# A change to a kernel

A Trainium2 kernel in Tile. Each change is traced through the code before it is run; then its result is given, and at the end why.

## The inputs

From the reference program:

~~~python
D_MODEL = 1024
BATCH = 1
SEQ = 1024
DEPTH = 1
HEAD_DIM = 64
N_HEADS_A = 8
N_HEADS_B = 8
N_HEADS = N_HEADS_A + N_HEADS_B
D_A = N_HEADS_A * HEAD_DIM
D_B = N_HEADS_B * HEAD_DIM
D_MIX = D_A + D_B
N_IDX_HEADS = 4
IDX_DIM = 64
TOPK_MAX = 256
DIL_PATTERNS = ((128, 1), (512, 4), (2048, 16))
BLOCK = 128
N_BUCKETS = 32
MAX_DISTANCE = 128
EPS = 1e-6
SPLITS = (D_A, D_A, D_A, D_A, N_IDX_HEADS * IDX_DIM, IDX_DIM, N_IDX_HEADS, D_B, D_B, D_B, D_B)
D_IN = sum(SPLITS)
kernel_name = "hybrid_dsa_dilated_parallel_heads"
_drawn_inputs = setup_inputs
def setup_inputs(seed: int = 0) -> dict:
    key = jax.random.key(seed)
    ks = jax.random.split(key, 9)
    x = jax.random.normal(ks[0], (BATCH, SEQ, D_MODEL), jnp.float32)
    norm_gain = 1.0 + 0.02 * jax.random.normal(ks[1], (DEPTH, D_MODEL), jnp.float32)
    w_in = jax.random.normal(ks[2], (DEPTH, D_MODEL, D_IN), jnp.float32) * D_MODEL ** -0.5
    w_out = jax.random.normal(ks[3], (DEPTH, D_MIX, D_MODEL), jnp.float32) * D_MIX ** -0.5
    rel_bias = 0.1 * jax.random.normal(ks[4], (N_BUCKETS, N_HEADS), jnp.float32)
    q_norm_a = 1.0 + 0.02 * jax.random.normal(ks[5], (DEPTH, HEAD_DIM), jnp.float32)
    k_norm_a = 1.0 + 0.02 * jax.random.normal(ks[6], (DEPTH, HEAD_DIM), jnp.float32)
    q_norm_b = 1.0 + 0.02 * jax.random.normal(ks[7], (DEPTH, HEAD_DIM), jnp.float32)
    k_norm_b = 1.0 + 0.02 * jax.random.normal(ks[8], (DEPTH, HEAD_DIM), jnp.float32)
    return {"x": x, "norm_gain": norm_gain, "w_in": w_in, "w_out": w_out, "rel_bias": rel_bias,
            "q_norm_a": q_norm_a, "k_norm_a": k_norm_a, "q_norm_b": q_norm_b, "k_norm_b": k_norm_b}
def setup_inputs(seed=0):
    import zlib
    import numpy as np
    out = dict(_drawn_inputs(seed))
    spreads = {}
    factors = {'norm_gain': 8.0,
     'rel_bias': 8.0,
     'q_norm_a': 8.0,
     'k_norm_a': 8.0,
     'q_norm_b': 8.0,
     'k_norm_b': 8.0}
    for name, (base, spread) in spreads.items():
        noise = np.random.default_rng([zlib.crc32(name.encode()), seed]).standard_normal(out[name].shape)
        drawn = base * np.exp(spread * noise) if base else spread * noise
        out[name] = __import__('jax').numpy.asarray(drawn.astype(out[name].dtype))
    for name, factor in factors.items():
        out[name] = (out[name] * factor).astype(out[name].dtype)
    return out
~~~

## The kernel

This version passes the check below.

~~~python
import math
from contextlib import ExitStack
import numpy as np
import concourse.bass as bass
import concourse.tile as tile
from concourse import mybir
from concourse._compat import with_exitstack
F32 = mybir.dt.float32
F32R = mybir.dt.float32r
BF16 = mybir.dt.bfloat16
I16 = mybir.dt.int16
I32 = mybir.dt.int32
U16 = mybir.dt.uint16
AF = mybir.ActivationFunctionType
OP = mybir.AluOpType
AX = mybir.AxisListType
S = 1024
D = 1024
P = 128
NB = S // P
KT = D // P
HD = 64
NPAIR = 8
TOPK = 256
EPS = 1e-6
NEG = -1e30
FILL = -3e38
IDXC = 324
ROWL = 1152
ORDER = [4, 5, 6, 7, 0, 1, 2, 3]
CFG = dict(
    w=9, raw=3, praw=2, kst=3, q=4, v=5, g=5, qT=2, T=2, L=6, pt=2, s=2, proj=2, ptp=2, o=1, tr=1,
    qhl=1, kb=1, f2=3, wpos=0, kdel=(7.5, 13, 16), gw=(7, 8, 7, 8, 8, 8, 9, 9), goff=5, lead=2, late=6,
    outa=3, sq=0.4, qt=0.9, sel=((0, [2, 3], -8, 34), (0, [4, 5, 6], -6, 29), (1, [7], -4, 30)),
    as_=0.5, ab=0.5, at=0.3, gpos=0.7, ahead=1, c0=4, ik=0.3, iq=0.3, is_=0.4,
)
@with_exitstack
def kernel_body(ctx: ExitStack, tc: tile.TileContext, xT, x, w_idx, w_pair, w_out, gain,
                       rel_bias, onehot, lnn, qna, kna, qnb, knb, out):
    nc = tc.nc
    PSUM = bass.MemoryType.PSUM
    cp = ctx.enter_context(tc.tile_pool(name="const", bufs=1))
    sm = ctx.enter_context(tc.tile_pool(name="small", bufs=4))
    xp = ctx.enter_context(tc.tile_pool(name="xT", bufs=1))
    wp = ctx.enter_context(tc.tile_pool(name="w", bufs=1))
    ps = ctx.enter_context(tc.tile_pool(name="ps", bufs=1, space=PSUM))
    dr = ctx.enter_context(tc.tile_pool(name="dr", bufs=1, space=bass.MemoryType.DRAM))
    def f32(ap):
        return ap.bitcast(F32)
    rg = ctx.enter_context(tc.tile_pool(name="rings", bufs=1, side="right"))
    left = ExitStack()
    p1 = left.enter_context(tc.tile_pool(name="p1", bufs=1))
    marks = []
    now = [0.0]
    def mark(ins):
        marks.append((now[0], ins))
    def pace(ins):
        old = [m for m in marks if m[0] <= now[0] - CFG["ahead"]]
        if old:
            tc.add_manual_dep(ins.ins, old[-1][1].ins.name,
                              mybir.DependencyInfo(mybir.DependencyClass.NoSync, mybir.DependencyReason.DATA),
                              reason="pace")
    def load_w_kt(src, eng=None):
        hi = wp.tile([P, 512], F32R, name="wh", tag="wh", bufs=CFG["w"])
        lo = wp.tile([P, 512], F32R, name="wl", tag="wl", bufs=CFG["w"])
        raw = wp.tile([P, 512], F32, name="raw", tag="raw", bufs=CFG["raw"])
        nc.sync.dma_start(raw, src)
        nc.scalar.copy(hi, raw)
        (eng or nc.gpsimd).tensor_tensor(lo, raw, f32(hi), OP.subtract)
        return hi, lo
    turn = [0]
    def stage(shape):
        turn[0] ^= 1
        return wp.tile(shape, F32, name="stage", tag=("wl", "wh")[turn[0]], bufs=CFG["w"])
    def load_wi_kt(src):
        raw = stage([P, IDXC])
        nc.sync.dma_start(raw, src)
        return raw
    def split_wi_kt(kt):
        raw = Wi[kt]
        hi = p1.tile([P, IDXC], F32R, name="wih", tag="wih", bufs=KT)
        lo = p1.tile([P, IDXC], F32R, name="wil", tag="wil", bufs=KT)
        nc.scalar.copy(hi, raw)
        (nc.vector if kt % 2 else nc.gpsimd).tensor_tensor(lo, raw, f32(hi), OP.subtract)
        Wi[kt] = hi, lo
    gt = cp.tile([P, KT], F32, name="gt")
    nc.sync.dma_start(gt, gain)
    Wi = []
    Wi.append(load_wi_kt(w_idx[0]))
    jp = p1.tile([P, P], F32, name="jp", tag="jp", bufs=1)
    nc.gpsimd.iota(jp, pattern=[[1, P]], base=0, channel_multiplier=-1, allow_small_or_imprecise_dtypes=True)
    identr = cp.tile([P, P], F32R, name="identr")
    nc.vector.tensor_scalar(identr, jp, 0.0, None, op0=OP.is_equal)
    identf = f32(identr)
    mhalf = cp.tile([P, 8], F32, name="mhalf")
    nc.vector.memset(mhalf, -0.5)
    rr = cp.tile([P, NB], F32, name="rr")
    sc = {i: cp.tile([P, (i + 1) * P], F32, name=f"sc{i}") for i in range(2, NB)}
    xh, xl, xtok, xraw = {}, {}, {}, {}
    def load_x(tb):
        xraw[tb] = [stage([P, 4, P]) for j in range(2)]
        for j in range(2):
            n = 2 if tb == 0 and j == 0 else 4
            for a in range(0, 4, n):
                nc.sync.dma_start(xraw[tb][j][:, a:a + n, :], xT[tb, :, 4 * j + a:4 * j + a + n, :])
    def load_tok(tb):
        xtok[tb] = [stage([P, 512]) for j in range(2)]
        for j in range(2):
            nc.sync.dma_start(xtok[tb][j], x[tb * P:(tb + 1) * P, 512 * j:512 * j + 512])
    def split_x(tb, j):
        if j == 0:
            xh[tb] = xp.tile([P, KT, P], F32R, name=f"xh{tb}", tag=f"xh{tb}", bufs=1)
            xl[tb] = xp.tile([P, KT, P], F32R, name=f"xl{tb}", tag=f"xl{tb}", bufs=1)
        n = 2 if tb == 0 and j == 0 else 4
        for a in range(0, 4, n):
            js = slice(4 * j + a, 4 * j + a + n)
            h, l, raw = xh[tb][:, js, :], xl[tb][:, js, :], xraw[tb][j][:, a:a + n, :]
            nc.vector.tensor_tensor(raw, raw, gt[:, js].unsqueeze(2).to_broadcast([P, n, P]), OP.mult)
            nc.scalar.copy(h, raw)
            nc.gpsimd.tensor_tensor(l, raw, f32(h), OP.subtract)
    def row_scale(tb):
        m2 = sm.tile([P, 2], F32, name="m2", tag="m2")
        for j, xt in enumerate(xtok[tb]):
            nc.scalar.activation(xt, xt, AF.Square, accum_out=m2[:, j:j + 1])
        ms = sm.tile([P, 1], F32, name="ms", tag="ms")
        nc.vector.tensor_tensor(ms, m2[:, 0:1], m2[:, 1:2], OP.add)
        nc.vector.tensor_scalar(ms, ms, 1.0 / D, EPS, OP.mult, OP.add)
        nc.gpsimd.tensor_tensor(rr[:, tb:tb + 1], ms, mhalf[:, 0:1], OP.pow)
    def dup_hi(t, h):
        return t.rearrange("p h (a d) -> p h a d", d=HD)[:, :h, 0:3:2, :]
    kist = p1.tile([P, S], F32R, name="kist", tag="kist", bufs=1)
    ihl = {}
    def indexer_proj(tb, W):
        st = {}
        def group(kt):
            if kt == 0:
                st["pp"] = ps.tile([P, 512], F32, name="pi", tag="ptp", bufs=CFG["ptp"])
            pp = st["pp"][:, :IDXC]
            hi, lo = W[kt]
            nc.tensor.matmul(pp, xh[tb][:, kt, :], hi, start=(kt == 0), stop=False)
            nc.tensor.matmul(pp, xh[tb][:, kt, :], lo, start=False, stop=False)
            nc.tensor.matmul(pp, xl[tb][:, kt, :], hi, start=False, stop=(kt == KT - 1))
        def finish():
            pp = st["pp"]
            r = rr[:, tb:tb + 1]
            hl = p1.tile([P, 5, 192], F32R, name="ihl", tag="ihl", bufs=2)
            src = pp[:, :320].rearrange("p (h d) -> p h d", d=64)
            nc.scalar.activation(dup_hi(hl, 5), src.unsqueeze(2).to_broadcast([P, 5, 2, HD]), AF.Copy, scale=r)
            nc.vector.scalar_tensor_tensor(hl[:, :, 64:128], src, r, f32(hl[:, :, 0:64]), OP.mult, OP.subtract)
            wv = sm.tile([P, 4], F32, name="wv", tag="wv")
            nc.vector.tensor_scalar(wv, pp[:, 320:324], r, 1.0 / 16.0, OP.mult, OP.mult)
            ihl[tb] = hl, wv
        return [((j + 0.5) / KT, lambda j=j: group(j)) for j in range(KT)] + [(1.0, finish)]
    def indexer_score(tb):
        hl, wv = ihl[tb]
        qs = {}
        def kpart():
            pk = ps.tile([P, 512], F32R, name="pk", tag="o", bufs=CFG["o"])
            nc.tensor.transpose(pk[:, 0:P], hl[:, 4, 0:P], identr)
            nc.scalar.copy(kist[:, tb * P:(tb + 1) * P], f32(pk[:, 0:P]))
        def qpart(g):
            pq = ps.tile([P, 512], F32R, name="pq", tag="o", bufs=CFG["o"])
            for j in range(2):
                t = hl[:, 2 * g + j, :]
                nc.tensor.transpose(pq[:, (2 * j) * P:(2 * j + 1) * P], t[:, 0:128], identr)
                nc.tensor.transpose(pq[:, (2 * j + 1) * P:(2 * j + 2) * P], t[:, 64:192], identr)
            qt = p1.tile([P, 2, 2, P], F32R, name="qit", tag="qit", bufs=2)
            nc.scalar.copy(qt.rearrange("p a b c -> p (a b c)"), f32(pq))
            qs[g] = qt
        def part(c0, h):
            w = min(512, (tb + 1) * P - c0)
            acc = sc[tb][:, c0:c0 + w]
            qt = qs[h // 2]
            sp = ps.tile([P, 512], F32, name="sp", tag="s", bufs=CFG["s"])
            nc.tensor.matmul(sp[:, :w], qt[:, h % 2, 0, :], kist[:, c0:c0 + w], start=True, stop=False)
            nc.tensor.matmul(sp[:, :w], qt[:, h % 2, 1, :], kist[:, c0:c0 + w], start=False, stop=True)
            if h == 0:
                nc.vector.tensor_scalar(acc, sp[:, :w], 0.0, wv[:, 0:1], OP.max, OP.mult)
            else:
                rl = wp.tile([P, 512], F32, name="rl", tag="raw", bufs=CFG["raw"])
                nc.scalar.activation(rl[:, :w], sp[:, :w], AF.Relu)
                nc.vector.scalar_tensor_tensor(acc, rl[:, :w], wv[:, h:h + 1], acc, OP.mult, OP.add)
        def mask():
            dg = sc[tb][:, tb * P:(tb + 1) * P]
            nc.gpsimd.affine_select(dg, dg, pattern=[[-1, P]], compare_op=OP.is_ge, fill=FILL, base=0, channel_multiplier=1)
        ev = [(CFG["ik"], kpart)]
        if tb >= 2:
            ev += [(CFG["iq"], lambda: qpart(0)), (CFG["iq"] + 0.1, lambda: qpart(1))]
            parts = [(c0, h) for h in range(4) for c0 in range(0, (tb + 1) * P, 512)]
            a = CFG["is_"]
            ev += [(a + (0.98 - a) * (j + 0.3) / len(parts), lambda c0=c0, h=h: part(c0, h)) for j, (c0, h) in enumerate(parts)]
            ev.append((0.99, mask))
        return ev
    def select_mask(i, t, need):
        w = (i + 1) * P
        s = sc[i]
        e, c = scratch(BF16), scratch(I16)
        nc.vector.tensor_scalar(e[:, :w], s, t, None, OP.is_equal)
        nc.vector.tensor_tensor_scan(c[:, :w], e[:, :w], e[:, :w], 0.0, OP.add, OP.add)
        nc.vector.scalar_tensor_tensor(e[:, :w], c[:, :w], need, e[:, :w], OP.is_gt, OP.mult)
        nc.vector.scalar_tensor_tensor(s, s, t, e[:, :w], OP.is_lt, OP.max)
        nc.vector.tensor_scalar(s, s, NEG, None, OP.mult)
    def selector(blocks):
        n = len(blocks)
        thr = cp.tile([P, n], I32, name=f"thr{blocks[0]}")
        cnt = cp.tile([P, n], F32, name=f"cnt{blocks[0]}")
        rej = cp.tile([P, n], I32, name=f"rej{blocks[0]}")
        need = cp.tile([P, n], F32, name=f"need{blocks[0]}")
        def count(j, op, scalar):
            w = (blocks[j] + 1) * P
            nc.vector.tensor_scalar(junk(w), sc[blocks[j]], scalar, None, op, OP.add, accum_out=cnt[:, j:j + 1])
        def update(b):
            if b == 31:
                nc.vector.tensor_scalar(rej, cnt, float(TOPK), -1.0, OP.is_lt, OP.mult)
                nc.vector.tensor_scalar(thr, rej, 1 << 30, None, OP.bitwise_xor)
                return
            nc.vector.tensor_scalar(rej, cnt, float(TOPK), float(1 << b), OP.is_lt, OP.mult)
            if b > 0:
                nc.vector.scalar_tensor_tensor(thr, rej, 1 << (b - 1), thr, OP.bitwise_xor, OP.bitwise_xor)
            else:
                nc.vector.tensor_tensor(thr, rej, thr, OP.bitwise_xor)
        steps = []
        for b in range(31, -1, -1):
            for j in range(n):
                steps.append(lambda j=j, b=b: count(j, OP.is_ge, 0.0 if b == 31 else f32(thr[:, j:j + 1])))
            steps.append(lambda b=b: update(b))
        for j in range(n):
            steps.append(lambda j=j: count(j, OP.is_gt, f32(thr[:, j:j + 1])))
        steps.append(lambda: nc.vector.tensor_scalar(need, cnt, -2.0, 2.0 * TOPK, OP.mult, OP.add))
        for j in range(n):
            steps.append(lambda j=j: select_mask(blocks[j], f32(thr[:, j:j + 1]), need[:, j:j + 1]))
        return steps
    def act_selector(i):
        w = (i + 1) * P
        key = sc[i].bitcast(I32)
        hi = sc[i].bitcast(I16).rearrange("p (n t) -> p n t", t=2)[:, :, 1]
        lo = sc[i].bitcast(U16).rearrange("p (n t) -> p n t", t=2)[:, :, 0]
        bias = cp.tile([P, 1], F32, name=f"abias{i}")
        sgn = cp.tile([P, 1], F32, name=f"asgn{i}")
        rej = cp.tile([P, 1], F32, name=f"arej{i}")
        thr = cp.tile([P, 1], F32, name=f"athr{i}")
        need = cp.tile([P, 1], F32, name=f"aneed{i}")
        def order(c0):
            c1 = min(c0 + 512, w)
            nc.vector.tensor_scalar(sc[i][:, c0:c1], sc[i][:, c0:c1], 0.0, None, OP.add)
            m = scratch(I32)[:, :c1 - c0]
            nc.vector.tensor_scalar(m, key[:, c0:c1], 31, 0x7FFFFFFF, OP.arith_shift_right, OP.bitwise_and)
            nc.vector.tensor_tensor(key[:, c0:c1], key[:, c0:c1], m, OP.bitwise_xor)
        def start(first):
            nc.vector.memset(bias, first)
        def count(src):
            jk = scratch(BF16)
            nc.scalar.activation(jk[:, :w], src, AF.Sign, bias=bias, accum_out=sgn)
        def update(b):
            nc.vector.tensor_scalar(rej, sgn, float(2 * TOPK - w), float(1 << b), OP.is_lt, OP.mult)
            if b:
                nc.vector.scalar_tensor_tensor(bias, bias, -float(1 << (b - 1)), rej, OP.add, OP.add)
            else:
                nc.vector.scalar_tensor_tensor(thr, bias, -0.5, rej, OP.add, OP.add)
        def join(c0):
            c1 = min(c0 + 512, w)
            m = scratch(F32)[:, :c1 - c0]
            nc.vector.tensor_scalar(m, hi[:, c0:c1], thr, 65536.0, OP.add, OP.mult)
            nc.vector.tensor_tensor(sc[i][:, c0:c1], m, lo[:, c0:c1], OP.add)
        def over():
            nc.vector.tensor_scalar(thr, thr, -1.0, None, OP.mult)
            nc.vector.tensor_scalar(junk(w), sc[i], thr, None, OP.is_gt, OP.add, accum_out=sgn)
            nc.vector.tensor_scalar(need, sgn, -2.0, 2.0 * TOPK, OP.mult, OP.add)
        steps = [lambda c0=c0: order(c0) for c0 in range(0, w, 512)]
        for half in range(2):
            steps.append(lambda half=half: start(-32767.5 if half else 0.5))
            for b in range(15, -1, -1):
                steps.append(lambda half=half: count(sc[i] if half else hi))
                steps.append(lambda b=b: update(b))
            if half == 0:
                steps += [lambda c0=c0: join(c0) for c0 in range(0, w, 512)]
        steps += [over, lambda: select_mask(i, thr, need)]
        return steps
    rowd = dr.tile([16, ROWL], F32, name="rowd")
    rowt = {}
    def load_rows():
        rowt["rb"] = cp.tile([32, 16], F32, name="rb")
        nc.sync.dma_start(rowt["rb"], rel_bias)
        negr = p1.tile([16, P], F32, name="negr", tag="jp", bufs=1)
        nc.vector.memset(negr, NEG)
        nc.sync.dma_start(rowd[:, S:S + P], negr)
        for c in range(2):
            oh = rg.tile([32, 512], F32, name="oh", tag="praw", bufs=CFG["praw"])
            nc.sync.dma_start(oh, onehot[:, 512 * c:512 * c + 512])
            ln = stage([16, 512])
            nc.sync.dma_start(ln, lnn[:, 512 * c:512 * c + 512])
            rowt[c] = oh, ln
    def build_rows(c):
        oh, ln = rowt[c]
        pb = ps.tile([P, 512], F32, name="pb", tag="proj", bufs=CFG["proj"])
        nc.tensor.matmul(pb[:16, :], rowt["rb"], oh, start=True, stop=True)
        nc.vector.tensor_tensor(ln, ln, pb[:16, :], OP.add)
        nc.sync.dma_start(rowd[:, 512 * c:512 * c + 512], ln)
    def load_T(head):
        t = sb.tile([P, S], F32, name="T", tag="T", bufs=CFG["T"])
        sk = dr.tile([P, ROWL + 1], F32, name=f"skew{head}")
        row = rowd[head:head + 1, :]
        nc.sync.dma_start(sk[:, :ROWL], bass.AP(tensor=row.tensor, offset=row.offset, ap=[[0, P], [1, ROWL]]))
        base = sk[0:1, 127:128]
        nc.sync.dma_start(t, bass.AP(tensor=base.tensor, offset=base.offset, ap=[[ROWL, P], [1, S]]))
        return t
    gk = {}
    def head_gains():
        for nm, a, b in (("a", qna, kna), ("b", qnb, knb)):
            ga = p1.tile([P, HD], F32, name=f"gq{nm}", tag="gq", bufs=1)
            gb = cp.tile([P, HD], F32, name=f"gk{nm}")
            nc.sync.dma_start(ga, bass.AP(tensor=a.tensor, offset=a.offset, ap=[[0, P], [1, HD]]))
            nc.sync.dma_start(gb, bass.AP(tensor=b.tensor, offset=b.offset, ap=[[0, P], [1, HD]]))
            nc.vector.scalar_tensor_tensor(gb, gb, HD ** -0.5, ga, OP.mult, OP.mult)
            gk[nm] = gb
    class Pair:
        pass
    def make_pair(i):
        p = Pair()
        p.i, p.n = i, ORDER[i]
        p.is_a = p.n < 4
        p.eng = nc.vector if i >= CFG["late"] else nc.gpsimd
        p.q, p.v, p.g, p.k, p.W, p.T, p.hl = {}, {}, {}, {}, {}, {}, {}
        p.duo = [{} for _ in range(NB // 2)]
        return p
    class Item:
        pass
    def proj_item(p, tb):
        it = Item()
        st = {}
        duo, j = p.duo[tb // 2], tb % 2
        def group(kt):
            if kt == 0:
                st["pp"] = ps.tile([P, 512], F32, name="pp", tag="proj", bufs=CFG["proj"])
            pp = st["pp"]
            hi, lo = p.W[kt]
            pace(nc.tensor.matmul(pp, xh[tb][:, kt, :], hi, start=(kt == 0), stop=False))
            nc.tensor.matmul(pp, xh[tb][:, kt, :], lo, start=False, stop=False)
            nc.tensor.matmul(pp, xl[tb][:, kt, :], hi, start=False, stop=(kt == KT - 1))
        def finish():
            if j == 1:
                duo["raw"] = rg.tile([P, 2, 8, HD], F32, name="praw", tag="praw", bufs=CFG["praw"])
            raw = duo["raw"]
            nc.scalar.activation(raw[:, j].rearrange("p h d -> p (h d)"), st["pp"], AF.Copy, scale=rr[:, tb:tb + 1])
            if j == 1:
                return
            sq = rg.tile([P, 2, 4, HD], F32, name="sq", tag="sq", bufs=1)
            nc.scalar.activation(sq, raw[:, :, :4, :], AF.Square)
            ss = sm.tile([P, 8], F32, name="ss", tag="ss")
            nc.vector.tensor_reduce(ss, sq.rearrange("p b h d -> p (b h) d"), AX.X, OP.add)
            nc.vector.tensor_scalar(ss, ss, 1.0 / HD, EPS, OP.mult, OP.add)
            mu = sm.tile([P, 2, 4], F32, name="mu", tag="mu")
            nc.gpsimd.tensor_tensor(mu.rearrange("p b h -> p (b h)"), ss, mhalf, OP.pow)
            v = rg.tile([P, 2, 4, HD], F32R, name="v", tag="v", bufs=CFG["v"])
            nc.scalar.copy(v[:, :, 0:4:3, :], raw[:, :, 4:6, :])
            p.eng.tensor_tensor(v[:, :, 1:3, :], raw[:, :, 4:6, :], f32(v[:, :, 0:4:3, :]), OP.subtract)
            p.v[tb // 2] = v
            th = rg.tile([P, 2, 2, HD], F32, name="th", tag="sq", bufs=1)
            nc.scalar.activation(th, raw[:, :, 6:8, :], AF.Tanh, scale=0.5)
            g = rg.tile([P, 2, 2, HD], F32, name="g", tag="g", bufs=CFG["g"])
            nc.vector.scalar_tensor_tensor(g.rearrange("p b h d -> p b (h d)"), th.rearrange("p b h d -> p b (h d)"), 1.0,
                                           raw[:, :, 6:8, :].rearrange("p b h d -> p b (h d)"), OP.add, OP.mult)
            p.g[tb // 2] = g
            kk = raw[:, :, 2:4, :]
            gb = gk["a" if p.is_a else "b"]
            p.eng.tensor_tensor(kk, kk, gb.unsqueeze(1).unsqueeze(1).to_broadcast([P, 2, 2, HD]), OP.mult)
            duo["mu"] = mu
        def finish2():
            if j == 1:
                return
            raw, mu = duo["raw"], duo["mu"]
            kk = raw[:, :, 2:4, :]
            p.eng.tensor_tensor(kk, kk, mu[:, :, 2:4].unsqueeze(3).to_broadcast([P, 2, 2, HD]), OP.mult)
            k = rg.tile([P, 2, 2, P], F32R, name="k", tag="ktok", bufs=CFG["kb"])
            nc.scalar.copy(k[:, :, :, 0:64], kk)
            p.eng.tensor_tensor(k[:, :, :, 64:128], kk, f32(k[:, :, :, 0:64]), OP.subtract)
            duo["k"] = k
            q = rg.tile([P, 2, 2, HD], F32, name="q", tag="q", bufs=CFG["q"])
            p.eng.tensor_tensor(q, raw[:, :, 0:2, :], mu[:, :, 0:2].unsqueeze(3).to_broadcast([P, 2, 2, HD]), OP.mult)
            p.q[tb // 2] = q
        def later():
            if j == 1:
                return
            pk = ps.tile([P, 2, 2, P], F32R, name="pk", tag="tr", bufs=CFG["tr"])
            for b in range(2):
                for h in range(2):
                    nc.tensor.transpose(pk[:, h, b, :], duo["k"][:, b, h, :], identr)
            s, o = tb // 4, (tb % 4) * P
            if s not in p.k:
                p.k[s] = rg.tile([P, 2, 512], F32R, name="kst", tag="kst", bufs=CFG["kst"])
            nc.scalar.copy(p.k[s][:, :, o:o + 2 * P], f32(pk.rearrange("p h b t -> p h (b t)")))
        it.groups = [lambda kt=kt: group(kt) for kt in range(KT)]
        def weight(kt):
            if kt not in p.W:
                p.W[kt] = load_w_kt(w_pair[p.n, kt], nc.vector if p.i >= CFG["late"] and kt % 2 else None)
        it.finish, it.finish2, it.later = finish, finish2, later
        it.tb = tb
        it.pre = lambda: None
        it.weights = [lambda kt=kt: weight(kt) for kt in range(KT)] if tb == NB - 1 else []
        return it
    mixh_d = dr.tile([NB, P, NPAIR, P], F32, name="mixh_d")
    mixl_d = dr.tile([NB, P, NPAIR, P], F32, name="mixl_d")
    class Unit:
        pass
    def chunks_of(qb):
        return list(range(0, (qb + 1) * P, 512))
    def split_q(p, s):
        q = p.q[s].rearrange("p b h d -> p (b h) d")
        hl = sb.tile([P, 4, 192], F32R, name="qhl", tag="qhl", bufs=CFG["qhl"])
        nc.scalar.copy(dup_hi(hl, 4), q.unsqueeze(2).to_broadcast([P, 4, 2, HD]))
        p.eng.tensor_tensor(hl[:, :, 64:128], q, f32(hl[:, :, 0:64]), OP.subtract)
        p.hl[2 * s] = p.hl[2 * s + 1] = hl
    def transpose_q(p, s):
        hl = p.hl[2 * s]
        for qb in (2 * s + 1, 2 * s):
            pq = ps.tile([P, 512], F32R, name="pq", tag="tr", bufs=CFG["tr"])
            for h in range(2):
                t = hl[:, 2 * (qb % 2) + h, :]
                nc.tensor.transpose(pq[:, (2 * h) * P:(2 * h + 1) * P], t[:, 0:128], identr)
                nc.tensor.transpose(pq[:, (2 * h + 1) * P:(2 * h + 2) * P], t[:, 64:192], identr)
            qt = sb.tile([P, 2, 2, P], F32R, name="qt", tag="qT", bufs=CFG["qT"])
            nc.scalar.copy(qt.rearrange("p a b c -> p (a b c)"), f32(pq))
            p.hl[qb] = qt
    class Block:
        pass
    def make_unit(p, s, h, blk):
        u = Unit()
        u.p, u.s, u.h, u.blk = p, s, h, blk
        L, mns = {}, {}
        def scores(qb, ci, last):
            nk = (qb + 1) * P
            col0 = S - P - P * qb
            c0 = 512 * ci
            w = min(512, nk - c0)
            if qb not in mns:
                mns[qb] = [sm.tile([P, 2], F32, name="mn", tag="mn"), 0]
            mn, done = mns[qb]
            sp = ps.tile([P, 512], F32, name="sp", tag="s", bufs=CFG["s"])
            qt = p.hl[qb]
            kk = p.k[ci][:, h, :w]
            mark(nc.tensor.matmul(sp[:, :w], qt[:, h, 0, :], kk, start=True, stop=False))
            nc.tensor.matmul(sp[:, :w], qt[:, h, 1, :], kk, start=False, stop=True)
            l = sb.tile([P, 512], F32, name="L", tag="L", bufs=CFG["L"])
            bias = p.T[h][:, col0 + c0:col0 + c0 + w]
            if p.is_a and qb >= 2:
                nc.gpsimd.tensor_tensor(l[:, :w], bias, sc[qb][:, c0:c0 + w], OP.add)
                bias = l[:, :w]
            nc.vector.tensor_tensor_reduce(l[:, :w], sp[:, :w], bias, -1.0,
                                           3e38 if done == 0 else mn[:, done - 1:done],
                                           OP.add, OP.min, mn[:, done:done + 1])
            mns[qb][1] = done + 1
            L[qb, ci] = l
            if last:
                j = qb - 2 * s
                for c in range(len(chunks_of(qb))):
                    w = min(512, nk - 512 * c)
                    l = L[qb, c][:, :w]
                    nc.scalar.activation(l, l, AF.Exp, bias=mn[:, done:done + 1], scale=-1.0,
                                         accum_out=blk.den[:, j, h, c:c + 1])
        u.S = []
        for qb in (2 * s + 1, 2 * s):
            cs = list(range(len(chunks_of(qb))))[::-1]
            for c in cs:
                u.S.append(lambda qb=qb, c=c, last=(c == cs[-1]): scores(qb, c, last))
        T = {}
        def pt(kp):
            t = ps.tile([P, 512], F32, name="pt", tag="ptp", bufs=CFG["ptp"])
            slots = [(2 * kp, 2 * s), (2 * kp, 2 * s + 1)]
            slots += [(2 * kp + 1, 2 * s), (2 * kp + 1, 2 * s + 1)] if kp < s else [(2 * kp + 1, 2 * s + 1)]
            for si, (kb, qb) in enumerate(slots):
                o = (kb % 4) * P
                mark(nc.tensor.transpose(t[:, si * P:(si + 1) * P], L[qb, kb // 4][:, o:o + P], identf))
            w = len(slots) * P
            th = sb.tile([P, 512], F32R, name="pth", tag="pth", bufs=CFG["pt"])
            tl = sb.tile([P, 512], F32R, name="ptl", tag="ptl", bufs=CFG["pt"])
            nc.scalar.copy(th[:, :w], t[:, :w])
            nc.vector.tensor_tensor(tl[:, :w], t[:, :w], f32(th[:, :w]), OP.subtract)
            T[kp] = th, tl
        def pv(kp):
            if kp == 0 and h == 0:
                blk.po = ps.tile([P, 2, 256], F32, name="po", tag="o", bufs=CFG["o"])
            po = blk.po
            for j in range(2):
                vv = p.v[kp][:, j, 2 * h:2 * h + 2, :].rearrange("p a b -> p (a b)")
                for n, t in enumerate(T[kp]):
                    if j and kp == s:
                        nc.tensor.matmul(po[:, h, 128:256], vv, t[:, 256:384], start=False, stop=(n == 1))
                    else:
                        nc.tensor.matmul(po[:, h, :], vv, t[:, 256 * j:256 * j + 256],
                                         start=(kp == 0 and j == 0 and n == 0), stop=False)
        u.B = []
        for kp in range(s + 1):
            u.B.append(lambda kp=kp: pt(kp))
            if kp:
                u.B.append(lambda kp=kp: pv(kp - 1))
        u.B.append(lambda: pv(s))
        return u
    def make_gate(p, s, blk):
        if s >= 2:
            nc.vector.tensor_tensor(blk.den[:, :, :, 0], blk.den[:, :, :, 0], blk.den[:, :, :, 1], OP.add)
        rd = sm.tile([P, 2, 2], F32, name="rd", tag="rd")
        nc.vector.reciprocal(rd, blk.den[:, :, :, 0])
        blk.g2 = sb.tile([P, 2, 2, HD], F32, name="g2", tag="g2", bufs=1)
        p.eng.tensor_tensor(blk.g2, p.g[s], rd.unsqueeze(3).to_broadcast([P, 2, 2, HD]), OP.mult)
    def combine(p, s, blk):
        po = blk.po
        pg = ps.tile([P, 512], F32, name="pg", tag="tr", bufs=CFG["tr"])
        for j in range(2):
            nc.tensor.transpose(pg[:, j * P:(j + 1) * P], blk.g2[:, j].rearrange("p h d -> p (h d)"), identf)
        mx = sb.tile([P, 256], F32, name="mx", tag="g2", bufs=1)
        nc.scalar.copy(mx[0:64, :], po[64:128, 0, :])
        nc.scalar.copy(mx[64:128, :], po[0:64, 1, :])
        nc.vector.tensor_tensor(mx[0:64, :], mx[0:64, :], po[0:64, 0, :], OP.add)
        nc.vector.tensor_tensor(mx[64:128, :], mx[64:128, :], po[64:128, 1, :], OP.add)
        nc.vector.scalar_tensor_tensor(mx, mx, 0.5, pg[:, :256], OP.mult, OP.mult)
        mh = sb.tile([P, 256], F32R, name="mh", tag="mh", bufs=1)
        ml = sb.tile([P, 256], F32R, name="ml", tag="ml", bufs=1)
        nc.scalar.copy(mh, mx)
        nc.gpsimd.tensor_tensor(ml, mx, f32(mh), OP.subtract)
        for d, t in ((mixh_d, mh), (mixl_d, ml)):
            nc.sync.dma_start(d[2 * s:2 * s + 2, :, p.n, :].rearrange("b p t -> p b t"),
                              f32(t).rearrange("p (b t) -> p b t", t=P))
    part = dr.tile([S, D], F32, name="part")
    Wo = {}
    def out_item(tb, k0, src, dst):
        it = Item()
        st = {}
        def group(half, j):
            if j == 0 and half == 0:
                st["xr"] = rg.tile([P, 2, 512], F32, name="xr", tag="praw", bufs=CFG["praw"])
                nc.sync.dma_start(st["xr"].rearrange("p a b -> p (a b)"), src[tb * P:(tb + 1) * P, :])
            if j == 0:
                st["pp"] = ps.tile([P, 512], F32, name="pp", tag="proj", bufs=CFG["proj"])
            m, pp = st["m"], st["pp"]
            hi, lo = Wo[half, k0 + j]
            pace(nc.tensor.matmul(pp, m[0][:, j, :], hi, start=(j == 0), stop=False))
            nc.tensor.matmul(pp, m[0][:, j, :], lo, start=False, stop=False)
            nc.tensor.matmul(pp, m[1][:, j, :], hi, start=False, stop=(j == 3))
            if j == 3:
                xr = st["xr"][:, half]
                nc.vector.tensor_tensor(xr, xr, pp, OP.add)
                nc.sync.dma_start(dst[tb * P:(tb + 1) * P, 512 * half:512 * half + 512], xr)
        def pre():
            st["m"] = [xp.tile([P, 4, P], F32R, name="mo", tag=f"{t}{tb}", bufs=1) for t in ("xh", "xl")]
            nc.gpsimd.dma_start(st["m"][0], mixh_d[tb, :, k0:k0 + 4, :])
            nc.gpsimd.dma_start(st["m"][1], mixl_d[tb, :, k0:k0 + 4, :])
        it.pre = pre
        it.groups = [lambda half=half, j=j: group(half, j) for half in range(2) for j in range(4)]
        def weight(half, j):
            Wo[half, k0 + j] = load_w_kt(w_out[half, k0 + j], nc.vector if k0 == 0 and j % 2 else None)
        it.weights = [lambda half=half, j=j: weight(half, j) for half in range(2) for j in range(4)] if tb == NB - 1 else []
        it.finish = it.finish2 = it.later = lambda: None
        it.tb = tb
        return it
    load_x(0)
    for kt in range(1, KT):
        Wi.append(load_wi_kt(w_idx[kt]))
    load_tok(0)
    for tb in range(1, NB):
        load_x(tb)
        load_tok(tb)
    load_rows()
    head_gains()
    for j in range(2):
        split_x(0, j)
        for kt in range(4 * j, 4 * j + 4):
            split_wi_kt(kt)
    pairs = [make_pair(i) for i in range(NPAIR)]
    down = list(range(NB - 1, -1, -1))
    C = []
    for p in pairs:
        C += [proj_item(p, tb) for tb in down]
    C += [out_item(tb, 4, x, part) for tb in down]
    while len(C) < NB * (NPAIR + 1) + CFG["lead"] - 8 + CFG["outa"]:
        C.append(None)
    C += [out_item(tb, 0, part, out) for tb in down]
    units = []
    for p in pairs:
        for s in range(3, -1, -1):
            blk = Block()
            blk.p, blk.s = p, s
            for h in range(2):
                units.append(make_unit(p, s, h, blk))
    def unit(k):
        return units[k] if 0 <= k < len(units) else None
    phase = {}
    waste = cp.tile([P, S], mybir.dt.int8, name="waste")
    def junk(w):
        return waste[:, :w]
    def scratch(dt):
        n = 1024 if dt in (BF16, I16) else 512
        if "sb" in phase:
            return sb.tile([P, n], dt, name="jk", tag="L", bufs=CFG["L"])
        return p1.tile([P, n], dt, name="jk", tag="jk", bufs=1)
    sels = [((act_selector(b[0]) if act else selector(b)), (lo, hi)) for act, b, lo, hi in CFG["sel"]]
    def idx_events(tb):
        ev = []
        for t in (2 * tb + 1, 2 * tb + 2):
            if t < NB:
                p = 0.1 + 0.5 * ((t - 1) % 2)
                ev += [(p, lambda t=t: split_x(t, 0)), (p + 0.25, lambda t=t: split_x(t, 1))]
        for t in (2 * tb, 2 * tb + 1):
            if t < NB:
                ev.append((0.3 + 0.4 * (t % 2), lambda t=t: row_scale(t)))
        if tb < NB:
            ev += indexer_proj(tb, Wi)
        if tb:
            ev += indexer_score(tb - 1)
        if tb in (3, 4):
            ev.append((0.95, lambda: build_rows(tb - 3)))
        return ev
    k0 = -NB - CFG["lead"] - CFG["c0"]
    stream = []
    for n, it in enumerate(C):
        if it is None:
            continue
        t = 8 * n
        stream += [(t + j + 0.5, g) for j, g in enumerate(it.groups)]
        stream += [(t - 8 + j + CFG["wpos"], g) for j, g in enumerate(it.weights)]
        stream += [(t - 4, it.pre), (t + 8, it.finish), (t + 8 + CFG["f2"], it.finish2),
                   (t + 8 + CFG["kdel"][min(it.tb, 2)], it.later)]
    stream.sort(key=lambda e: e[0])
    share = [0]
    for w in CFG["gw"]:
        share.append(share[-1] + w * 64.0 / sum(CFG["gw"]))
    def place(k):
        if 0 <= k <= len(units):
            return 8 * (NB + CFG["lead"]) + CFG["goff"] + 64 * (k // 8) + share[k % 8]
        if k < 0:
            return 8 * (NB + CFG["lead"] + k) + CFG["goff"] * max(0, 1 + k / 4)
        return place(len(units)) + 8 * (k - len(units))
    def run_slot(k):
        ev = []
        if k - k0 <= NB:
            ev += idx_events(k - k0)
        g0, g1 = place(k), place(k + 1)
        while stream and stream[0][0] < g1:
            t, f = stream.pop(0)
            ev.append(((t - g0) / (g1 - g0), f))
        att = []
        u = unit(k - 1)
        if u and u.h == 1:
            att.append(lambda: combine(u.p, u.s, u.blk))
        w = unit(k + 2)
        if w and w.h == 0:
            for h in range(2):
                if h not in w.p.T:
                    ev.append((0.0, lambda h=h: w.p.T.__setitem__(h, load_T(2 * w.p.n + h))))
            ev.append((CFG["sq"], lambda: split_q(w.p, w.s)))
            ev.append((CFG["qt"], lambda: transpose_q(w.p, w.s)))
        a = []
        un = unit(k + 1)
        if un:
            if un.h == 0:
                un.blk.den = sm.tile([P, 2, 2, 2], F32, name="den", tag="den")
            a = list(un.S)
        v = unit(k)
        b = list(v.B) if v else []
        if v and v.h == 1:
            b.insert(int(len(b) * CFG["gpos"]), lambda: make_gate(v.p, v.s, v.blk))
        att += [g for _, g in sorted([((j + CFG["as_"]) / len(a), g) for j, g in enumerate(a)] +
                                     [((j + CFG["ab"]) / len(b), g) for j, g in enumerate(b)], key=lambda t: t[0])]
        ev += [((j + CFG["at"]) / len(att), g) for j, g in enumerate(att)]
        for st, (lo, hi) in sels:
            if lo <= k < hi:
                ss = st[len(st) * (k - lo) // (hi - lo):len(st) * (k + 1 - lo) // (hi - lo)]
                ev += [((j + 0.6) / len(ss), g) for j, g in enumerate(ss)]
        for e in sorted(ev, key=lambda t: t[0]):
            now[0] = k + e[0]
            e[1]()
    k = k0
    while stream or k <= len(units):
        if k == k0 + NB + 1:
            left.close()
            sb = ctx.enter_context(tc.tile_pool(name="sb", bufs=1, reuse_waits="tile"))
            phase["sb"] = sb
        run_slot(k)
        k += 1
def _buckets():
    d = np.arange(S)
    df = np.maximum(d, 1).astype(np.float32)
    large = 16 + (np.log(df / np.float32(16)) / math.log(8.0) * 16).astype(np.int32)
    return np.where(d < 16, d, np.minimum(large, 31))
def _layout(inputs):
    c = np.ascontiguousarray
    x = np.asarray(inputs["x"])[0]
    w_in = np.asarray(inputs["w_in"])[0]
    w_out = np.asarray(inputs["w_out"])[0]
    d = np.arange(S)[::-1]
    bk = _buckets()[d]
    onehot = (np.arange(32)[:, None] == bk[None, :]).astype(np.float32)
    cntn = (d <= 128).astype(int) + ((d % 4 == 0) & (d <= 512)) + (d % 16 == 0)
    row = np.where(cntn > 0, np.log(np.maximum(cntn, 1)), NEG).astype(np.float32)
    lnn = np.zeros((16, S), np.float32)
    lnn[8:] = row
    cols = []
    for n in range(NPAIR):
        if n < 4:
            base = [0, 512, 1024, 1536]
            o = 128 * n
        else:
            base = [2372, 2884, 3396, 3908]
            o = 128 * (n - 4)
        cols.append(np.concatenate([np.arange(b + o, b + o + 128) for b in base]))
    w_pair = np.stack([w_in[:, cc].reshape(KT, P, 512) for cc in cols])
    return {
        "xT": c(x.T.reshape(KT, P, NB, P).transpose(2, 1, 0, 3)),
        "x": c(x),
        "w_idx": c(w_in[:, 2048:2372].reshape(KT, P, IDXC)),
        "w_pair": c(w_pair),
        "w_out": c(w_out.reshape(KT, P, 2, 512).transpose(2, 0, 1, 3)),
        "gain": c(np.asarray(inputs["norm_gain"])[0].reshape(KT, P).T),
        "rel_bias": c(np.asarray(inputs["rel_bias"])),
        "onehot": onehot,
        "lnn": lnn,
        "qna": c(np.asarray(inputs["q_norm_a"])[0]),
        "kna": c(np.asarray(inputs["k_norm_a"])[0]),
        "qnb": c(np.asarray(inputs["q_norm_b"])[0]),
        "knb": c(np.asarray(inputs["k_norm_b"])[0]),
    }
def kernel(**inputs):
    import concourse.bacc as _bacc
    from concourse.bass_utils import run_bass_kernel_spmd as _run
    nc = _bacc.Bacc("TRN2", target_bir_lowering=False, num_devices=1)
    arrays, args = {}, []
    for name, a in _layout(inputs).items():
        arrays[f"in_{name}_dram"] = a
        args.append(nc.dram_tensor(f"in_{name}_dram", a.shape, mybir.dt.from_np(a.dtype), kind="ExternalInput").ap())
    args.append(nc.dram_tensor("out_0_dram", (S, D), F32, kind="ExternalOutput").ap())
    with tile.TileContext(nc, schedule_with_timeline_sim=True) as tc:
        kernel_body(tc, *args)
    r = _run(nc, [arrays], core_ids=[0])
    return np.asarray(r.results[0]["out_0_dram"]).reshape(1, S, D)
~~~

## The check

Each version is built for the chip and then run in the instruction-level simulator with its race detector on. The run must end, and the outputs must be finite and agree with the reference within bounds. A version can fail by a data race, a semaphore race, a deadlock, NaN or inf, wrong values, a read of memory that it has not written, or a refusal by the build. The simulator fills memory that was never written with NaN and refuses most reads of bytes that still belong to an earlier tile. Tile gives a tile its slot at its first write; tiles of one tag take their slots in the order in which the code first writes them, while other ready work may be reordered; a deadlock over slots is found when the kernel is built.

## Change 1, to the kernel above

~~~diff
--- before.py
+++ after.py
@@ -31,7 +31,7 @@
 CFG = dict(
     w=9, raw=3, praw=2, kst=3, q=4, v=5, g=5, qT=2, T=2, L=6, pt=2, s=2, proj=2, ptp=2, o=1, tr=1,
     qhl=1, kb=1, f2=3, wpos=0, kdel=(7.5, 13, 16), gw=(7, 8, 7, 8, 8, 8, 9, 9), goff=5, lead=2, late=6,
-    outa=3, sq=0.4, qt=0.9, sel=((0, [2, 3], -8, 34), (0, [4, 5, 6], -6, 29), (1, [7], -4, 30)),
+    outa=3, sq=0.4, qt=0.9, sel=(([2, 3, 4], (-9, 18, 23, 32)), ([5, 6, 7], (-6, 20, 24, 29))), ask=24,
     as_=0.5, ab=0.5, at=0.3, gpos=0.7, ahead=1, c0=4, ik=0.3, iq=0.3, is_=0.4,
 )
 @with_exitstack
@@ -200,82 +200,105 @@
         nc.vector.scalar_tensor_tensor(e[:, :w], c[:, :w], need, e[:, :w], OP.is_gt, OP.mult)
         nc.vector.scalar_tensor_tensor(s, s, t, e[:, :w], OP.is_lt, OP.max)
         nc.vector.tensor_scalar(s, s, NEG, None, OP.mult)
-    def selector(blocks):
-        n = len(blocks)
-        thr = cp.tile([P, n], I32, name=f"thr{blocks[0]}")
-        cnt = cp.tile([P, n], F32, name=f"cnt{blocks[0]}")
-        rej = cp.tile([P, n], I32, name=f"rej{blocks[0]}")
-        need = cp.tile([P, n], F32, name=f"need{blocks[0]}")
-        def count(j, op, scalar):
-            w = (blocks[j] + 1) * P
-            nc.vector.tensor_scalar(junk(w), sc[blocks[j]], scalar, None, op, OP.add, accum_out=cnt[:, j:j + 1])
-        def update(b):
-            if b == 31:
-                nc.vector.tensor_scalar(rej, cnt, float(TOPK), -1.0, OP.is_lt, OP.mult)
-                nc.vector.tensor_scalar(thr, rej, 1 << 30, None, OP.bitwise_xor)
-                return
-            nc.vector.tensor_scalar(rej, cnt, float(TOPK), float(1 << b), OP.is_lt, OP.mult)
-            if b > 0:
-                nc.vector.scalar_tensor_tensor(thr, rej, 1 << (b - 1), thr, OP.bitwise_xor, OP.bitwise_xor)
-            else:
-                nc.vector.tensor_tensor(thr, rej, thr, OP.bitwise_xor)
+    class Search:
+        pass
+    def search(blocks):
+        g = Search()
+        g.blocks, n = blocks, len(blocks)
+        for nm, dt in (("thr", I32), ("rej", I32), ("top", I32), ("cnt", F32), ("up", F32), ("res", F32), ("need", F32), ("bad", F32)):
+            setattr(g, nm, cp.tile([P, n], dt, name=f"{nm}{blocks[0]}"))
+        g.y8 = cp.tile([P, n, 8], F32, name=f"y8{blocks[0]}")
+        return g
+    def count(g, j, op, scalar, cnt):
+        b = g.blocks[j]
+        nc.vector.tensor_scalar(junk((b + 1) * P), sc[b], scalar, None, op, OP.add, accum_out=cnt[:, j:j + 1])
+    def update(g, b):
+        if b == 31:
+            nc.vector.tensor_scalar(g.rej, g.cnt, float(TOPK), -1.0, OP.is_lt, OP.mult)
+            nc.vector.tensor_scalar(g.thr, g.rej, 1 << 30, None, OP.bitwise_xor)
+            return
+        nc.vector.tensor_scalar(g.rej, g.cnt, float(TOPK), float(1 << b), OP.is_lt, OP.mult)
+        if b > 0:
+            nc.vector.scalar_tensor_tensor(g.thr, g.rej, 1 << (b - 1), g.thr, OP.bitwise_xor, OP.bitwise_xor)
+        else:
+            nc.vector.tensor_tensor(g.thr, g.rej, g.thr, OP.bitwise_xor)
+    def bit_steps(g, bits):
         steps = []
-        for b in range(31, -1, -1):
+        for b in bits:
+            for j in range(len(g.blocks)):
+                steps.append(lambda j=j, b=b: count(g, j, OP.is_ge, 0.0 if b == 31 else f32(g.thr[:, j:j + 1]), g.cnt))
+            steps.append(lambda b=b: update(g, b))
+        return steps
+    def upper_steps(g):
+        return bit_steps(g, range(31, 15, -1))
+    def read_steps(g):
+        n = len(g.blocks)
+        def edge():
+            nc.vector.tensor_scalar(g.top, g.thr, 0x7FFF, None, OP.bitwise_xor)
+        def largest(j, c0):
+            b = g.blocks[j]
+            c1 = min(c0 + 512, (b + 1) * P)
+            y = scratch(F32)[:, :c1 - c0]
+            t = f32(g.top[:, j:j + 1])
+            nc.vector.tensor_scalar(y, sc[b][:, c0:c1], t, FILL, OP.is_gt, OP.mult)
+            nc.vector.tensor_tensor(y, y, sc[b][:, c0:c1], OP.add)
+            nc.vector.max(g.y16[:, j, c0 // 64:c0 // 64 + 8] if (b + 1) * P > 512 else g.y8[:, j, :], y)
+        def pick():
+            for j, b in enumerate(g.blocks):
+                if (b + 1) * P > 512:
+                    nc.vector.max(g.y8[:, j, :], g.y16[:, j, :])
+            nc.vector.tensor_scalar(g.up, g.up, -1.0, float(TOPK), OP.mult, OP.add)
+            nc.vector.tensor_scalar(g.up, g.up, 8.0, None, OP.min)
             for j in range(n):
-                steps.append(lambda j=j, b=b: count(j, OP.is_ge, 0.0 if b == 31 else f32(thr[:, j:j + 1])))
-            steps.append(lambda b=b: update(b))
+                nc.vector.scalar_tensor_tensor(g.y8[:, j, :], ranks, g.up[:, j:j + 1], g.y8[:, j, :], OP.is_equal, OP.mult)
+            nc.vector.tensor_reduce(g.res, g.y8, AX.X, OP.add)
+        def proof():
+            nc.vector.tensor_scalar(g.bad, g.bad, float(TOPK), None, OP.is_lt)
+            nc.vector.tensor_scalar(g.up, g.need, float(TOPK), None, OP.is_ge)
+            nc.vector.tensor_tensor(g.bad, g.bad, g.up, OP.add)
+        g.y16 = cp.tile([P, n, 16], F32, name=f"y16{g.blocks[0]}")
+        steps = [edge]
         for j in range(n):
-            steps.append(lambda j=j: count(j, OP.is_gt, f32(thr[:, j:j + 1])))
-        steps.append(lambda: nc.vector.tensor_scalar(need, cnt, -2.0, 2.0 * TOPK, OP.mult, OP.add))
+            steps.append(lambda j=j: count(g, j, OP.is_gt, f32(g.top[:, j:j + 1]), g.up))
+            for c0 in range(0, (g.blocks[j] + 1) * P, 512):
+                steps.append(lambda j=j, c0=c0: largest(j, c0))
+        steps.append(pick)
         for j in range(n):
-            steps.append(lambda j=j: select_mask(blocks[j], f32(thr[:, j:j + 1]), need[:, j:j + 1]))
+            steps.append(lambda j=j: count(g, j, OP.is_ge, g.res[:, j:j + 1], g.bad))
+            steps.append(lambda j=j: count(g, j, OP.is_gt, g.res[:, j:j + 1], g.need))
+        steps.append(proof)
         return steps
-    def act_selector(i):
-        w = (i + 1) * P
-        key = sc[i].bitcast(I32)
-        hi = sc[i].bitcast(I16).rearrange("p (n t) -> p n t", t=2)[:, :, 1]
-        lo = sc[i].bitcast(U16).rearrange("p (n t) -> p n t", t=2)[:, :, 0]
-        bias = cp.tile([P, 1], F32, name=f"abias{i}")
-        sgn = cp.tile([P, 1], F32, name=f"asgn{i}")
-        rej = cp.tile([P, 1], F32, name=f"arej{i}")
-        thr = cp.tile([P, 1], F32, name=f"athr{i}")
-        need = cp.tile([P, 1], F32, name=f"aneed{i}")
-        def order(c0):
-            c1 = min(c0 + 512, w)
-            nc.vector.tensor_scalar(sc[i][:, c0:c1], sc[i][:, c0:c1], 0.0, None, OP.add)
-            m = scratch(I32)[:, :c1 - c0]
-            nc.vector.tensor_scalar(m, key[:, c0:c1], 31, 0x7FFFFFFF, OP.arith_shift_right, OP.bitwise_and)
-            nc.vector.tensor_tensor(key[:, c0:c1], key[:, c0:c1], m, OP.bitwise_xor)
-        def start(first):
-            nc.vector.memset(bias, first)
-        def count(src):
-            jk = scratch(BF16)
-            nc.scalar.activation(jk[:, :w], src, AF.Sign, bias=bias, accum_out=sgn)
-        def update(b):
-            nc.vector.tensor_scalar(rej, sgn, float(2 * TOPK - w), float(1 << b), OP.is_lt, OP.mult)
-            if b:
-                nc.vector.scalar_tensor_tensor(bias, bias, -float(1 << (b - 1)), rej, OP.add, OP.add)
-            else:
-                nc.vector.scalar_tensor_tensor(thr, bias, -0.5, rej, OP.add, OP.add)
-        def join(c0):
-            c1 = min(c0 + 512, w)
-            m = scratch(F32)[:, :c1 - c0]
-            nc.vector.tensor_scalar(m, hi[:, c0:c1], thr, 65536.0, OP.add, OP.mult)
-            nc.vector.tensor_tensor(sc[i][:, c0:c1], m, lo[:, c0:c1], OP.add)
-        def over():
-            nc.vector.tensor_scalar(thr, thr, -1.0, None, OP.mult)
-            nc.vector.tensor_scalar(junk(w), sc[i], thr, None, OP.is_gt, OP.add, accum_out=sgn)
-            nc.vector.tensor_scalar(need, sgn, -2.0, 2.0 * TOPK, OP.mult, OP.add)
-        steps = [lambda c0=c0: order(c0) for c0 in range(0, w, 512)]
-        for half in range(2):
-            steps.append(lambda half=half: start(-32767.5 if half else 0.5))
-            for b in range(15, -1, -1):
-                steps.append(lambda half=half: count(sc[i] if half else hi))
-                steps.append(lambda b=b: update(b))
-            if half == 0:
-                steps += [lambda c0=c0: join(c0) for c0 in range(0, w, 512)]
-        steps += [over, lambda: select_mask(i, thr, need)]
+    def ask(groups):
+        n = sum(len(g.blocks) for g in groups)
+        bad = cp.tile([P, n], F32, name="bad")
+        o = 0
+        for g in groups:
+            nc.vector.tensor_copy(bad[:, o:o + len(g.blocks)], g.bad)
+            o += len(g.blocks)
+        pf = ps.tile([P, 512], F32, name="pf", tag="tr", bufs=CFG["tr"])
+        nc.tensor.matmul(pf[:1, :n], ranks[:, 0:1], bad, start=True, stop=True)
+        flag["f"] = cp.tile([1, 1], F32, name="flagf")
+        flag["i"] = cp.tile([1, 1], I32, name="flag")
+        nc.vector.tensor_reduce(flag["f"], pf[0:1, :n], AX.X, OP.add)
+        nc.vector.tensor_copy(flag["i"], flag["f"])
+    def otherwise(groups):
+        with tc.tile_critical():
+            r = nc.vector.value_load(flag["i"][0:1, 0:1])
+            with nc.vector.If(r > 0):
+                for g in groups:
+                    for st in bit_steps(g, range(15, -1, -1)):
+                        st()
+                    nc.vector.tensor_copy(g.res, f32(g.thr))
+                    for j in range(len(g.blocks)):
+                        count(g, j, OP.is_gt, g.res[:, j:j + 1], g.need)
+    def mask_steps(g):
+        steps = [lambda: nc.vector.tensor_scalar(g.need, g.need, -2.0, 2.0 * TOPK, OP.mult, OP.add)]
+        for j in reversed(range(len(g.blocks))):
+            steps.append(lambda j=j: select_mask(g.blocks[j], g.res[:, j:j + 1], g.need[:, j:j + 1]))
         return steps
+    flag = {}
+    ranks = cp.tile([P, 8], F32, name="ranks")
+    nc.gpsimd.iota(ranks, pattern=[[1, 8]], base=1, channel_multiplier=0, allow_small_or_imprecise_dtypes=True)
     rowd = dr.tile([16, ROWL], F32, name="rowd")
     rowt = {}
     def load_rows():
@@ -589,10 +612,12 @@
         return waste[:, :w]
     def scratch(dt):
         n = 1024 if dt in (BF16, I16) else 512
-        if "sb" in phase:
-            return sb.tile([P, n], dt, name="jk", tag="L", bufs=CFG["L"])
-        return p1.tile([P, n], dt, name="jk", tag="jk", bufs=1)
-    sels = [((act_selector(b[0]) if act else selector(b)), (lo, hi)) for act, b, lo, hi in CFG["sel"]]
+        return sb.tile([P, n], dt, name="jk", tag="L", bufs=CFG["L"])
+    sels = []
+    groups = [search(b) for b, _ in CFG["sel"]]
+    for g, (_, (a, b, c, d)) in zip(groups, CFG["sel"]):
+        sels += [(upper_steps(g), (a, b)), (read_steps(g), (b, c)), (mask_steps(g), (c + 2, d))]
+    sels += [([lambda: ask(groups)], (CFG["ask"], CFG["ask"] + 1)), ([lambda: otherwise(groups)], (CFG["ask"] + 1, CFG["ask"] + 2))]
     def idx_events(tb):
         ev = []
         for t in (2 * tb + 1, 2 * tb + 2):
~~~

### Trace

1. Hunks, in the order of the diff.
 - `CFG["sel"]` becomes two groups, `[2, 3, 4]` with (-9, 18, 23, 32) and `[5, 6, 7]` with (-6, 20, 24, 29), and `ask=24` is new.
 - `selector` and `act_selector` go. `search`, `count`, `update`, `bit_steps`, `read_steps`, `ask`, `otherwise` and `mask_steps` come. New const tiles: eight [P,3] per group, `y8`, `y16`, `ranks`, `bad`, `flagf`, `flag`. PSUM tag `tr` gains `pf`.
 - `scratch` always uses `sb`, tag `L`. The `p1` tag `jk` is gone.
 - `sels` is rebuilt as ranges of slots.

2. Are scores written before the first count? `k0` = -8-2-4 = -14, and `indexer_score(tb - 1)` runs at `k - k0 = tb`, so `sc[t]` is written at slot t-13: sc2 at -11, sc3 at -10, sc4 at -9 (mask at 0.99), sc5 at -8, sc6 at -7, sc7 at -6. Group one has 16·4 = 64 upper steps over 27 slots. Slot -9 runs 64//27 = 2 of them, sc2 and sc3. Slot -8 runs steps 2 and 3, sc4 among them, after its mask. Group two has 64 steps over 26: slot -6 takes sc5 and sc6, slot -5 takes sc7. This closes on the integer division in `run_slot`.

3. Does `scratch` name `sb` too early? `sb` opens at `k0 + NB + 1` = -5. The upper steps use only `junk`, the const tile `waste`. The first `scratch` caller is `largest`, in slot 18 or later. Closed.

4. Order at the far end. Read steps end with slots 22 and 23, `ask` runs in 24, `otherwise` in 25. `mask_steps` starts at c+2 = 25 for group one, the slot of `otherwise`. It has 4 steps over 7 slots: slot 25 takes st[0:4//7], which is empty, and slot 26 takes the `need` line. Group two starts at 26. The masks therefore follow `otherwise` in code.

5. Are masks ready for attention? ORDER puts the A pairs at units 32 and up, and scores of unit 32 are written in slot 31 with qb 7 and 6. Group two finishes in slot 28. qb 5 and 4 are read in slot 33, and group one's last mask is in slot 31. Closed.

6. The bucket arithmetic. After bit 16, `update` has xored the trial bit 15 into `thr`. For a positive prefix the low half is 0x8000, and `0x7FFF` makes it 0xFFFF, the top of the bucket. For a negative one, bit 31 gives -1 xor 1<<30, so undecided bits are ones and the trial bit is 0; the low half is 0x7FFF and xor makes it 0x0000, the smallest magnitude, again the top value. `up`, the count above, is below 256, because the next bucket was refused.

7. `largest`: elements above the top become s + FILL, finite since |FILL| is 3e38 < 3.4e38. Masked elements are not above the top and stay at FILL. Blocks 4 to 7 are wider than 512 and write `y16` columns 0:8 (c0 = 0) and 8:16 (512//64 = 8); blocks 2 and 3 write `y8` directly. `pick` merges only the wide ones. No unwritten column is read.

8. `pick`: the rank is min(256 - up, 8), between 1 and 8. `ranks` holds 1..8 from base=1, so one column survives, and zeros are added to it exactly. Does a rank above 8 give a wrong answer? `proof` marks a row where count(>= res) < 256 or count(> res) >= 256. A rank clipped to 8 fails the first test unless ties make it right. Exact zeros from four inactive ReLUs are such a tie: the eighth is then zero too, and the test holds. The answer is right or flagged.

9. `need` after `proof` still holds count(> res); `up` is only overwritten. `mask_steps` turns it into 512 - 2·cnt, the form `select_mask` took before. Its scan adds `e` twice, so the factor of two is right.

10. `ask`: `ranks[:, 0:1]` is all ones, so the matmul sums `bad` over partitions into pf[0, :6]. TensorE writes PSUM, VectorE reduces it from PSUM into SBUF with one PSUM input; the Trainium skill allows both. `pf` shares `tr` with `pk`, `pq` and `pg`, is filled and read at once, and holds nothing else. The count is small and becomes an int32 exactly.

11. Can `L` deadlock? At s=3, unit k holds four tiles and unit k+1 writes four, interleaved with `pt`; the peak is five of six. `largest` adds one, `select_mask` two. A seventh waits for a tile of unit k, whose last readers are `pt` transposes needing only tiles already written. Those can go ahead as ready work. Once unit k is drained, unit k+1 holds at most four, and 4+2 = 6. No cycle.

12. SBUF bytes per partition, small tiles taken as 32. Const: 16896 (sc) + 512 + 96 + 64 + 512 + 1024 = 19104, plus the new 16·32 + 2·96 + 2·192 + 4·32 = 1216, gives 20320. Small 1024, xT 65536, w 43008, rings 44032: in all 173920. `sb` = 8192 + 3072 + 4096 + 12288 + 3072 + 8192 = 38912. Sum 212832 against about 208 KiB. Before, const 19520 made 212032. The new peak is 800 bytes higher. It fits, with next to nothing left.

13. `otherwise`: in `tile_critical`, VectorE loads `flag["i"]`, last written by the VectorE `tensor_copy`, and branches. Everything inside is VectorE on const tiles and `waste`. Inside, `count` writes `cnt` and `update` reads it at once. Is that a race? The Trainium skill warns that a VectorE read straight after a VectorE write is unsafe with no semaphore, and no wait is printed inside the block. Whether the builder supplies one there is not shown. It matters only if the branch is taken.

14. Is it taken? A bucket spans about 1/128 of its value. With 1024 scores and the threshold near the upper quartile, about 1024·0.32·0.6/128 ≈ 1.5 scores share it; needing a rank above 8 is about 3e-5 per row, under 1 in 30 over 768 rows. The zero plateau passes by step 8. So the branch is probably skipped, and `res` and `need` stand as written.

15. If skipped, does `thr` matter? Masks read `res` and `need` only. Closed.

16. Weighing: the values, order, slots and space close. The riskiest access is the conditional block, `nc.vector.value_load(flag["i"][0:1, 0:1])` and the unsynchronised VectorE chain behind it; a race there is possible only if some row fails the proof. Next is the very thin space margin. The line that carries correctness is `proof`, with `c + 2` keeping masks behind `otherwise`. The forecast is a pass.

Verdict before the run: it passes the check (chance of passing: 69 in 100).

### Result

The version passed the check.

## Why change 1 passed

A near version read memory that it had not written, or went out of bounds:

~~~text
RuntimeError: Attempt to read data for sbuf tensor y82_256 (id: 96) accessed memory that's uninitialized
~~~

From that version to this one:

~~~diff
--- before.py
+++ after.py
@@ -243,5 +243,5 @@
             nc.vector.tensor_scalar(y, sc[b][:, c0:c1], t, FILL, OP.is_gt, OP.mult)
             nc.vector.tensor_tensor(y, y, sc[b][:, c0:c1], OP.add)
-            nc.vector.max(g.y16[:, j, c0 // 64:c0 // 64 + 8], y)
+            nc.vector.max(g.y16[:, j, c0 // 64:c0 // 64 + 8] if (b + 1) * P > 512 else g.y8[:, j, :], y)
         def pick():
             for j, b in enumerate(g.blocks):
~~~

The likeliest break is in `read_steps`: `pick` reads all eight columns of `g.y8[:, j, :]` for every block, so each block needs a writer. Blocks 2 and 3 are 384 and 512 wide, so `(b + 1) * P > 512` is false and `pick` never merges `y16` into `y8` for them. In this version `largest` supplies the writer: its target is `g.y8[:, j, :]` when the block is not wider than 512. Blocks 4 to 7 have two chunks, written to columns 0:8 and 8:16 of `y16`, then merged.

The near version wrote `g.y16[:, j, c0 // 64:c0 // 64 + 8]` for all blocks. For blocks 2 and 3 `y8` had no writer, and the first `scalar_tensor_tensor` in `pick` read it. The message names `y82_256`, which fits `y8{blocks[0]}` with first block 2, the only group with narrow blocks; it does not name the reading instruction, but `pick` holds the only reads of `y8`. The deciding rule, that memory must be written before it is read, comes from the check and the message.

The rest holds by slot order: the masks start at `c + 2`, and slot 25 takes none of group one's four steps, so they follow `otherwise`. `proof` flags a row whose rank was clipped wrongly.

The trace in hindsight. The forecast was right. Step 7 decided it: "Blocks 2 and 3 write `y8` directly" is the line the near version lacked. The recount agrees: 64//27 = 2 steps in slot -9, six `bad` columns, a new const sum of 20320 and a total of 212832. The result settles the space margin of step 12 and the slot doubt of step 11. Step 11 leaned on the scheduler running ready `pt` work, and step 14 on a guessed score density. Step 13 rested on synchronisation in the critical block that is not printed. Whether the branch was taken is not shown, so the fallback's chain stays open: not run, as far as the result tells. A simulator pass settles nothing about it on the chip.

To carry over. When a merge step runs only for wide blocks, check that every narrow block has its own writer of the buffer the next step reads for all blocks, evaluating the width test at its boundary.
